# A change to a kernel

A Trainium2 kernel in raw Bass. Each change is traced through the code before it is run; then its result is given, and at the end why.

## The inputs

From the reference program:

~~~python
D_MODEL = 1024
BATCH = 1
SEQ = 512
DEPTH = 1
N_HEADS_A = 8
HEAD_DIM = 64
WIDTH_A = N_HEADS_A * HEAD_DIM
KV_RANK = 128
IDX_HEADS = 8
IDX_DIM = 64
TOPK_MAX = 256
N_HEADS_B = 8
WIDTH_B = N_HEADS_B * HEAD_DIM
BLOCK_Q = 128
N_BUCKETS = 32
MAX_EXACT = N_BUCKETS // 2
MAX_DISTANCE = 128
ATTN_SCALE = HEAD_DIM ** -0.5
IDX_SCALE = (IDX_HEADS ** -0.5) * (IDX_DIM ** -0.5)
N_GROUPS = 4
EXPERTS_PER_GROUP = 8
N_EXPERTS = N_GROUPS * EXPERTS_PER_GROUP
D_EXPERT = 256
TOP_K_INNER = 2
PLE_DIM = 256
EPS = 1e-6
_COLS = [
    ("q_a", WIDTH_A),
    ("c_kv", KV_RANK),
    ("q_idx", IDX_HEADS * IDX_DIM),
    ("k_idx", IDX_DIM),
    ("w_idx", IDX_HEADS),
    ("qkv_b", 3 * WIDTH_B),
    ("gate_a", D_MODEL),
    ("gate_b", D_MODEL),
]
IN_COLS = sum(c for _, c in _COLS)
DEPTH_2 = 2
N_META = 16
N_EVEN = (DEPTH_2 + 1) // 2
N_ODD = DEPTH_2 // 2
LRU_WIDTH = D_MODEL // 2
LRU_HEADS = 4
LRU_HEAD_DIM = LRU_WIDTH // LRU_HEADS
CONV_WIDTH = 4
LRU_C = 8.0
MLA_V = 64
def setup_inputs(seed=0):
    out = dict(first_inputs(seed))
    for name, value in second_inputs(seed + 1).items():
        if name != "x":
            out[name + "_2"] = value
    return out
def setup_inputs(seed=0):
    import zlib
    import numpy as np
    out = dict(_drawn_inputs(seed))
    spreads = {}
    factors = {'kv_norm': 2.809,
     'b_r1': 7.657,
     'b_r2': 6.272,
     'ple_norm': 5.872,
     'ev_conv_b_2': 27.248,
     'ev_b_rg_a_2': 200.0,
     'ev_b_rg_x_2': 200.0,
     'ev_q_norm_g_2': 8.0,
     'ev_kv_norm_g_2': 8.0,
     'ev_w_rg_a_2': 32.384,
     'ev_lru_lambda_2': 23.232,
     'ev_conv_w_2': 8.0,
     'ev_w_rg_x_2': 8.0}
    for name, (base, spread) in spreads.items():
        noise = np.random.default_rng([zlib.crc32(name.encode()), seed]).standard_normal(out[name].shape)
        drawn = base * np.exp(spread * noise) if base else spread * noise
        out[name] = jnp.asarray(drawn.astype(out[name].dtype))
    for name, factor in factors.items():
        out[name] = (out[name] * factor).astype(out[name].dtype)
    return out
~~~

## The kernel

This version passes the check below. Parts that the changes do not touch are left out, as marked.

~~~python
import math
from contextlib import ExitStack, contextmanager
import numpy as np
import concourse.bass as bass
from concourse import mybir
F32 = mybir.dt.float32
F32R = mybir.dt.float32r
ALU = mybir.AluOpType
ACT = mybir.ActivationFunctionType
AX = mybir.AxisListType.X
ds = bass.ds
P = 128
D = 1024
DT = D // P
SEQ = 512
# ... lines 16 to 18 left out
QT = SEQ // P
HEADS = 8
HD = 64
PAIRS = HEADS // 2
# ... lines 23 to 52 left out
for _n, _at in enumerate((3, 5, 8, 10, 13, 15, 18, 20)):
    MOE_ORDER.insert(_at, [EXPERTS + x for x in (2 * _n, 2 * _n + 1) if x < EXTRA])
MOE_COLUMN = [pair[0] // 2 for pair in MOE_ORDER]
PART = 2048
# ... lines 57 to 63 stand in the diff
        MOE_LOADS += [(_n, side, j) for j in range(2) for side in range(len(MOE_ORDER[_n]))]
        GATE_UP_DONE.append(len(MOE_LOADS))
# ... lines 66 to 68 left out
LOAD_AT = {load: at for at, load in enumerate(MOE_LOADS)}
EMPTY = 4096
N_USES = N_CHUNKS
SLOTS = 8
def use_of(name):
    names = [n for n, _ in CHUNKS]
    return sum(k for n, k in CHUNKS[:names.index(name)])
# ... lines 76 to 88 left out
        self.base, self.local, self.per, self.i = {}, {}, {}, None
    def value(self, name, back=0):
        at = self.base.get(name, 0) + self.local.get(name, 0) - back
        return at if self.i is None or not self.per.get(name) else self.i * self.per[name] + at
    def count(self, name, k=1):
        assert self.i is None or name in self.per, name
        self.local[name] = self.local.get(name, 0) + k
    def next(self, name, k=1):
        self.count(name, k)
        return self.value(name)
# ... lines 99 to 104 left out
        self.local, self.per = {}, per
# ... lines 106 to 112 left out
        self.local, self.per = {}, {}
def build(nc, a):
    ctx = ExitStack()
    with ctx:
        def sb(name, shape):
            return ctx.enter_context(nc.sbuf_tensor(name, shape, F32))
        with nc.sbuf_tensor("area", [P, 34688], F32) as AREA:
            pass
        with nc.sbuf_tensor("before_mixed", [P, 12672], F32), \
                nc.sbuf_tensor("mixed_high", [P, 16, SEQ], F32R) as YH, \
                nc.sbuf_tensor("mixed_low", [P, RET_HEADS * 5, 512], F32R) as YL:
            pass
        with nc.sbuf_tensor("before_branch", [P, 1024], F32), nc.sbuf_tensor("branch_parts", [P, 20, SEQ], F32R) as BRANCH:
            pass
        PARTS = ctx.enter_context(nc.sbuf_tensor("parts", [P, 34688], F32R))
        X = sb("residual", [P, DT, T2])
        with nc.sbuf_tensor("normed", [P, DT, T2], F32) as HN:
            pass
        HN_PARTS = ctx.enter_context(nc.sbuf_tensor("normed_parts", [P, DT * T2], F32R))
        with nc.sbuf_tensor("weights", [P, SLOTS, D], F32) as RING:
            pass
        RING_LOW = ctx.enter_context(nc.sbuf_tensor("weights_low", [P, SLOTS, D], F32R))
# ... lines 135 to 137 left out
        ps = ctx.enter_context(nc.psum_tensor("ps", [P, 8, 512], F32))
        IDENT, ONES, FLIP, NTRI, NONES = (CM[:, j] for j in range(5))
        MEAN = NONES
        def area(off, *shape):
            n = int(np.prod(shape))
            assert off + n <= 34688, (off, n)
            v = AREA[:, off:off + n]
            if len(shape) == 2:
                v = v.rearrange("p (a b) -> p a b", a=shape[0])
            if len(shape) == 3:
                v = v.rearrange("p (a b c) -> p a b c", a=shape[0], b=shape[1])
            return v
        CKV, KI = area(0, SEQ), area(512, SEQ)
# ... lines 151 to 157 stand in the diff
        SCORES = [area(o, P * (t + 1)) for t, o in enumerate(SCORE_OFF)]
        MASKS = [area(o + 1280, P * (t + 1)) for t, o in enumerate(SCORE_OFF)]
# ... lines 160 to 165 left out
        MERGED = area(7168, DT, SEQ)
# ... lines 167 to 172 left out
        WROUT = area(0, DT, 36)
# ... lines 174 to 176 left out
        BR = area(288, QT, 36)
# ... lines 178 to 183 left out
        TABLE = area(1024, 12, EXPERTS)
# ... lines 185 to 222 left out
        def part(off, *shape):
            v = PARTS[:, off:off + int(np.prod(shape))]
            return v.rearrange("p (a b) -> p a b", a=shape[0]) if len(shape) == 2 else v
        XH, XL = part(0, DT, N2), part(4224, DT, N2)
        FH, FL = part(12544, 16, N2), part(20992, 16, N2)
        XH1, XL1 = part(0, DT, SEQ), part(4096, DT, SEQ)
        FH1, FL1 = part(12800, 16, SEQ), part(20992, 16, SEQ)
        IN_MLP = [[part(8448 + D * j, D) for j in range(4)], None]
        ODD_AT = [33664, 32640]
        if use_of("odout") % 2:
            ODD_AT.reverse()
# ... lines 234 to 239 stand in the diff
        IN_WOUT = [[part(3072 + D * j, D) for j in range(2)], None]
        XHE, XLE = HN_PARTS[:, :].rearrange("p (a b) -> p a b", a=DT), part(17436, DT, N2)
        YHE, LATE = XHE, BRANCH[:, :, :].rearrange("p a b -> p (a b)")
        YLE = [LATE[:, at + N2 * j:at + N2 * j + N2] for at in (0, 5276) for j in range(PAIRS)]
        PH, PL = part(24448, DT, SEQ), part(28544, DT, SEQ)
        IN_PLE = [[part(32640 + D * j, D) for j in range(2)], None]
        IN_EVEN = [[part(21660 + D * j, D) for j in range(2)], None]
# ... lines 247 to 253 stand in the diff
        def high_slot(n, place):
            return EARLY[n] if n in EARLY else place[0][n % len(place[0])]
# ... lines 256 to 263 left out
        def square(i, v):
            return (HA if v < 2 else RK[:, :, B1])[:, 2 * i + v % 2]
        names = """consts norm_sq norm_sum norm_sd norm_out ctr act_ops dve_ops pool_ops
            tile_done act_evac dve_evac chunk_begun rel_done rel_sb rel_used score_sum score_cut score_mask
            bias_vec bias_dram bias_rows bias_flip small_in logits smax expd diag tr pt o_done o_evac staged
            z_done soft sp sp_masked c_done a_raw a_masked merged flip_done
            route_done route_ev route_e rank_done table_in table_rows table iota_in gate_on sg
# ... lines 271 to 277 stand in the diff
        x_in = [ctx.enter_context(nc.semaphore(f"x_in{j}")) for j in range(4)]
        y_in = [ctx.enter_context(nc.semaphore(f"y_in{t}")) for t in range(QT)]
        gathered, scattered = [S["gathered0"], S["gathered1"]], [S["scattered0"], S["scattered1"]]
        token_rows = nc.dram_tensor("token_rows", (SEQ, D), F32, kind="Internal")
        pair_rows = nc.dram_tensor("pair_rows", (PAIRED, D), F32, kind="Internal")
        bias_scratch = nc.dram_tensor("bias_scratch", (HEADS, BIAS_W), F32, kind="Internal")
        B1 = slice(META, T2)
        XA, HA = X[:, :, B1], HN[:, :, B1]
# ... lines 286 to 293 left out
        def _(sp):
# ... lines 295 to 297 left out
            def load(slot, chunk):
                sp.dma_start(RING[:, slot:slot + 1, :],
                             a["weights"][chunk].rearrange("a p n -> p a n")).then_inc(chunk_full[slot], 16)
# ... lines 301 to 303 left out
            def refill(use, chunk, back=0):
                sp.wait_ge(S["chunk_begun"], back + use - SLOTS + 2)
# ... lines 306 to 313 left out
            stream(SLOTS, PLE_AT, 0)
            def load_part(at):
# ... lines 316 to 323 left out
                else:
                    x = window - EXPERTS
                    first = sp.value_load(WTAB[:, x:x + 1], min_val=0, max_val=PARTS_EACH * (EXPERTS - 1))
                    filled = sp.value_load(WTAB[:, 16 + x:17 + x], min_val=0, max_val=1)
# ... lines 328 to 337 stand in the diff
            sp.wait_ge(S["act_evac"], 30 + 2 * QT)
            sp.dma_start(token_rows.ap().rearrange("(t p) d -> p t d", p=P), HTOK).then_inc(S["rows_out"], 16)
# ... lines 340 to 350 left out
            stream(PLE_AT + SLOTS - 1, N_USES, 0)
# ... lines 352 to 356 left out
        def _(pe):
            w = Counts(pe)
            mm = nc.tensor.matmul
            chunk = {"base": 0, "local": 0, "i": None, "per": 0}
# ... lines 361 to 371 left out
            def take():
                n = chunk["base"] + chunk["local"]
                chunk["local"] += 1
                fill = n // SLOTS + 1
                if chunk["i"] is not None:
                    fill = chunk["i"] * (chunk["per"] // SLOTS) + fill
                pe.wait_ge(chunk_full[n % SLOTS], fill * 16)
                return RING[:, n % SLOTS, :].rearrange("p (k c) -> p k c", k=DT)
            def take_parts(place):
                n = chunk["base"] + chunk["local"]
                chunk["local"] += 1
                pe.wait_ge(S["w_lo"], w.next("w_lo"))
                return [x.rearrange("p (k c) -> p k c", k=DT) for x in (high_slot(n, place), RING_LOW[:, n % SLOTS])]
            def begun(ins):
                ins.then_inc(S["chunk_begun"], 1)
# ... lines 387 to 410 left out
            def linear_split(high, low, place):
                b = bank()
                wh, wl = take_parts(place)
# ... lines 414 to 426 left out
            def body():
# ... lines 428 to 475 left out
                for m in range(4):
                    wh, wl = (x.rearrange("p k c -> p (k c)") for x in take_parts(IN_FIRST))
# ... lines 478 to 495 left out
                for t in range(QT):
                    b = bank()
                    if t == 0:
                        begun(mm(ps[:, b, 0:256], CKV[:, 0:P], wv[:, 0:256], start=True, stop=True))
# ... lines 500 to 506 left out
                pe_stick()
# ... lines 508 to 513 stand in the diff
                    for side, (high, low) in enumerate(((QAH, QAL), (QBH, QBL))):
                        for k in range(PAIRS):
                            if n == 0 and side:
                                pe.wait_ge(S["x_hi"], w.next("x_hi"))
                                pe.wait_ge(S["x_lo"], w.next("x_lo"))
                            for x in (high, low):
                                ins = mm(ps[:, b + side], wh[:, PAIRS * side + k], x[:, k], start=k == 0 and x is high, stop=False)
                                if k == side == 0 and x is high:
                                    begun(ins)
                    for side, high in enumerate((QAH, QBH)):
                        for k in range(PAIRS):
                            ins = mm(ps[:, b + side], wl[:, PAIRS * side + k], high[:, k], start=False, stop=k == PAIRS - 1)
                    ins.then_inc(S["tile_done"], 1)
                w.count("merged", DT)
                begin_stage("dve_evac")
                for n in range(DT):
                    wh, wl = take_parts(IN_WOUT)
                    b = bank()
                    for k in range(DT):
                        if n == 0:
                            pe.wait_ge(S["x_hi"], w.next("x_hi"))
                            pe.wait_ge(S["x_lo"], w.next("x_lo"))
# ... lines 536 to 542 left out
                pe.wait_ge(S["wr_in"], w.next("wr_in", 32))
# ... lines 544 to 547 left out
                ins.then_inc(S["route_t"], 1)
                pe.wait_ge(S["route_c"], 1)
# ... lines 550 to 605 left out
                for n in range(8):
# ... lines 607 to 620 left out
                    else:
                        wh, wl = take_parts(IN_PLE)
# ... lines 623 to 699 left out
            def even_pair():
                banks = [2 * bank() for _ in range(2)]
                pair = [take_parts(IN_MLP) for _ in range(2)]
                for side in range(2):
                    for c in range(2):
                        wh, wl = pair[c]
# ... lines 706 to 734 left out
            def linear2_parts(chunks, high, low, place=IN_MLP):
                b = 2 * bank()
                for m in range(chunks):
                    wh, wl = take_parts(place)
# ... lines 739 to 748 left out
            def linear_parts(chunks, high, low, place=IN_MLP, first=META):
                b = 2 * bank()
                for m in range(chunks):
                    wh, wl = take_parts(place)
# ... lines 753 to 913 left out
            def values(i):
                banks = {}
                for m in range(4):
                    wh, wl = (x.rearrange("p k c -> p (k c)") for x in take_parts(IN_ODD))
# ... lines 918 to 928 left out
            def pe_retention():
# ... lines 930 to 950 left out
                def sums(i):
                    pe.wait_ge(S["sq_added"], 3 * i + 3)
                    mm(ps[:, 7], ONES, square(i, 0), start=True, stop=True).then_inc(S["norm_sum"], 1)
                def mix(n, m):
                    wh, wl = take_parts(IN_ODD)
                    for k in range(DT):
                        kt = DT * m + k
                        if n == 0:
                            pe.wait_ge(S["y_lo"], kt + 1)
# ... lines 960 to 965 left out
                pe.wait_ge(S["roped"], 1)
# ... lines 967 to 996 left out
            def pe_dsa():
                units = [(i, t) for i in range(PAIRS) for t in range(QT)]
                def logits(u):
# ... lines 1000 to 1002 left out
                    for h in range(2):
                        r = slice(HD * h, HD * h + HD)
                        ins = mm(ps[:, 2 * (u % 2) + h, 0:P * (t + 1)], QA[r, i, P * t:P * t + P], KA[r, i, 0:P * (t + 1)],
                                 start=True, stop=True)
                    ins.then_inc(S["logits"], 1)
                def gate(u):
                    if u % 2 == 0:
# ... lines 1010 to 1020 stand in the diff
                    i, t = units[u]
                    if u:
# ... lines 1023 to 1029 left out
                def values(u):
# ... lines 1031 to 1036 left out
                                     VA[:, k, P * i + HD * h:P * i + HD * h + HD], PT[u % 2][:, h, P * k:P * k + P],
                                     start=k == 0, stop=k == t)
# ... lines 1039 to 1044 stand in the diff
                        logits(u + 1)
                    gate(u)
# ... lines 1047 to 1053 left out
            def pe_stick():
# ... lines 1055 to 1073 left out
                def values(u):
# ... lines 1075 to 1078 left out
                    for h in range(2):
                        ins = mm(ps[HD * h:HD * h + HD, 6, P * t:SEQ], VB[:, t, P * i + HD * h:P * i + HD * h + HD],
# ... lines 1081 to 1095 stand in the diff
                z(0)
                z(1)
                for u in range(n):
                    gate(u)
# ... lines 1100 to 1164 left out
        def _(act):
# ... lines 1166 to 1186 left out
            def body():
# ... lines 1188 to 1191 left out
                for t in range(DT):
                    if t % 2 == 0:
                        act.wait_ge(x_in[t // 2], 16)
                    fn(HA[:, t], XA[:, t], ACT.Square).then_inc(S["norm_sq"], 1)
# ... lines 1196 to 1199 left out
                for t in range(DT):
                    act.wait_ge(S["norm_out"], w.next("norm_out"))
                    fn(HH[:, t], HA[:, t], ACT.Copy).then_inc(S["x_hi"], 1)
# ... lines 1203 to 1214 left out
                fn(BVEC[:, 0:BIAS_W // 2], ps[0:HEADS, 6, 0:BIAS_W // 2], ACT.Copy)
                fn(BVEC[:, BIAS_W // 2:], ps[0:HEADS, 5, 0:BIAS_W // 2], ACT.Copy).then_inc(S["bias_dram"], 1)
                for n, (t, h) in enumerate((t, h) for t in range(1, QT) for h in range(HEADS)):
# ... lines 1218 to 1222 left out
                for h in range(HEADS):
                    act.wait_ge(S["flip_done"], w.next("flip_done"))
                    fn(BIAS[:, h], ps[:, 4 + h % 2], ACT.Copy).then_inc(S["bias_flip"], 1)
# ... lines 1226 to 1233 stand in the diff
                    evac(KA[:, j], bank(j))
                for t in range(QT):
# ... lines 1236 to 1240 left out
                first, last = use_of("merge"), use_of("wout")
                high(first, place=IN_MERGE, slots=-1)
                act.wait_ge(S["o_evac"], 8)
                for k in range(PAIRS):
# ... lines 1245 to 1251 stand in the diff
                        high(first + 2 + n, place=IN_MERGE)
                high(last, place=IN_WOUT)
                act.wait_ge(S["tile_done"], w.next("tile_done", DT))
                for n in range(DT):
                    act.wait_ge(S["merged"], w.next("merged"))
                    fn(merged_high(n), MERGED[:, n], ACT.Copy).then_inc(S["x_hi"], 1)
                for n in (1, 2, 3):
                    high(last + n, place=IN_WOUT, slots=-1)
# ... lines 1260 to 1262 left out
                for n in range(DT):
                    act.wait_ge(S["dve_evac"], w.next("dve_evac"))
                    fn(HA[:, n], XA[:, n], ACT.Square).then_inc(S["norm_sq"], 1)
# ... lines 1266 to 1268 left out
                act.wait_ge(S["route_t"], 1)
                fn(LOGITS_T[0:36], ps[0:36, 5], ACT.Copy)
                fn(LOGITS_T[64:100], ps[64:100, 5], ACT.Copy).then_inc(S["route_c"], 1)
# ... lines 1272 to 1277 left out
                def tokens(n):
                    act.wait_ge(S["xt_done"], 2 * n + 1)
                    fn(XW[n % 2][:, 0:4], ps[:, 6].rearrange("p (k c) -> p k c", k=4), ACT.Copy).then_inc(S["xw_evac"], 1)
# ... lines 1281 to 1283 left out
                def outputs(n):
# ... lines 1285 to 1287 left out
                    fn(YW[n % 2][:, 0:512], ps[:, 4], ACT.Copy).then_inc(S["y_evac"], 1)
# ... lines 1289 to 1299 left out
                for t in range(QT):
                    act.wait_ge(y_in[t], 16)
                    fn(YT[:, t, 0:D], YT[:, t, 0:D], ACT.Copy, scale=SMALL[:, 272 + t:273 + t]).then_inc(S["y_scaled"], 1)
# ... lines 1303 to 1307 left out
                for t in range(DT):
                    act.wait_ge(S["norm_out"], w.next("norm_out"))
                    fn(PH[:, t], HA[:, t], ACT.Copy).then_inc(S["x_hi"], 1)
# ... lines 1311 to 1462 left out
            def act_mla():
                def exponentials(h):
                    for j, (c, kw) in enumerate(TOK2):
                        n, width = 5 * h + j, T2 - max(c, META)
                        act.wait_ge(S["mla_s"], 2 + n)
                        if j == 0 and h >= 2:
                            act.wait_ge(S["mla_o"], h - 1)
                        fn(WIDE[h % 2][0:kw, RSC_OFF[j]:RSC_OFF[j] + width], ps[0:kw, n % 5, 0:width], ACT.Exp,
                           scale=MLA_SCALE).then_inc(S["mla_p"], 1)
                def inverse(h):
                    mine, other = (slice(0, HD), slice(HD, P)) if h % 2 == 0 else (slice(HD, P), slice(0, HD))
                    act.wait_ge(S["mla_o"], h + 1)
                    if h >= 2:
                        act.wait_ge(S["mla_y"], h - 1)
                    step(fn(RD[mine], ps[other, 5 + h % 2], ACT.Ln))
                    fn(RD[mine], RD[mine], ACT.Exp, scale=-1.0).then_inc(S["mla_d"], 1)
                act.wait_ge(S["mla_s"], 1)
                fn(WIDE_META[0:META], ps[0:META, 7, 0:P], ACT.Exp, scale=MLA_SCALE).then_inc(S["mla_p"], 1)
                def rounded(t, done):
                    act.wait_ge(S["lru_done" if t < PAIRS else "mla_y"], done)
                    fn(YHE[:, t], Y2[:, t], ACT.Copy).then_inc(S["x_hi"], 1)
                exponentials(0)
                for h in range(1, HEADS):
# ... lines 1486 to 1490 left out
                    if h == 3:
                        act.wait_ge(S["mla_ym"], 1)
# ... lines 1493 to 1496 left out
                    if h == 1:
                        act.wait_ge(S["mla_om"], 1)
                        step(fn(RD_META[0:HD], ps[HD:P, 7, P:P + HD], ACT.Ln))
                        step(fn(RD_META[HD:P], ps[0:HD, 7, P + HD:2 * P], ACT.Ln))
                        fn(RD_META, RD_META, ACT.Exp, scale=-1.0).then_inc(S["mla_dm"], 1)
# ... lines 1502 to 1506 left out
                for j in range(4, 8):
                    high(use_of("evout") + j, slots=-1)
            def act_dsa():
# ... lines 1510 to 1518 left out
                def copy(u):
                    keys = P * (units[u][1] + 1)
                    act.wait_ge(S["tr"], w.next("tr"))
# ... lines 1522 to 1534 stand in the diff
            def act_stick():
                units = [(i, t) for i in range(PAIRS) for t in reversed(range(QT))]
# ... lines 1537 to 1551 left out
                def outputs(i):
                    act.wait_ge(S["o_done"], w.next("o_done"))
                    fn(QB[:, i], ps[:, 6], ACT.Copy).then_inc(S["o_evac"], 1)
                soft(0)
                soft(1)
                for u in range(n):
# ... lines 1558 to 1563 stand in the diff
            def act_lru():
                for j in range(4):
                    act.wait_ge(S["lru_r"], w.next("lru_r"))
# ... lines 1567 to 1572 left out
                for j in range(4):
                    step(fn(Y2[:, j], LRU_T[:, j], ACT.Ln, bias=1.0))
                    fn(Y2[:, j], Y2[:, j], ACT.Exp, scale=-1.0).then_inc(S["lru_t"], 1)
                for j in range(4):
                    act.wait_ge(S["lru_r"], w.next("lru_r"))
                    fn(LRU_T[:, j], LRU_T[:, j], ACT.Sqrt).then_inc(S["lru_t"], 1)
                nc.scalar.preload_act_table_set("natural_log_exp_and_others")
            def layer_norm(kind, l):
# ... lines 1581 to 1588 left out
                if parts is not None:
                    for t in range(DT):
                        act.wait_ge(S["norm_out"], w.next("norm_out"))
                        fn(parts[:, t], h[:, t], ACT.Identity, bias=vec(f"ln_{kind}_b", 8 * l + t)).then_inc(S["x_hi"], 1)
# ... lines 1593 to 1596 left out
            def high(n, i=None, place=IN_MLP, slots=None):
                turn, back = n // SLOTS + 1, (slots or len(place[0])) - 2
                act.wait_ge(chunk_full[n % SLOTS], (turn if i is None else i + turn) * 16)
                if slots is None or slots > 0:
                    act.wait_ge(S["chunk_begun"], n - back if i is None else i * SLOTS + n - back)
                fn(high_slot(n, place), RING[:, n % SLOTS], ACT.Copy).then_inc(S["w_hi"], 1)
            def mlp(l):
# ... lines 1604 to 1606 left out
                for half in range(2):
                    with w.loop(2, tile_done=8, dve_evac=8) as i:
                        for j in range(8):
# ... lines 1610 to 1612 left out
                            if l:
                                fn(HA[:, j], ps[:, 2 * (j % 4)], ACT.Relu).then_inc(S["act_evac"], 1)
# ... lines 1615 to 1634 left out
        def _(dve):
# ... lines 1636 to 1662 left out
            def layer_norm(kind, l):
# ... lines 1664 to 1678 left out
                if parts:
                    dve.wait_ge(S["norm_out"], w.value("norm_out"))
                    for t in range(DT):
                        high, low = (p[:, t] for p in parts)
                        dve.wait_ge(S["x_hi"], w.next("x_hi"))
                        v.scalar_tensor_tensor(out=low, in0=h[:, t], scalar=vec(f"ln_{kind}_b", 8 * l + t), in1=high,
                                               op0=ALU.add, op1=ALU.subtract).then_inc(S["x_lo"], 1)
            def body():
# ... lines 1687 to 1690 left out
                for t in range(DT):
                    dve.wait_ge(S["x_hi"], w.next("x_hi"))
                    v.tensor_tensor(HL[:, t], HA[:, t], HH[:, t], ALU.subtract).then_inc(S["x_lo"], 1)
# ... lines 1694 to 1726 left out
                for k in range(PAIRS):
                    dve.wait_ge(S["x_hi"], w.next("x_hi"))
                    v.tensor_tensor(QBL[:, k], QB[:, k], QBH[:, k], ALU.subtract).then_inc(S["x_lo"], 1)
                v.tensor_scalar(MEAN, NONES, -1.0 / D, None, ALU.mult)
                for n in range(DT):
# ... lines 1732 to 1739 stand in the diff
                for n in range(DT):
                    dve.wait_ge(S["tile_done"], w.next("tile_done"))
                    accumulate(XA[:, n], ps[:, n % 4], 1.0)
                    total(n, HA, SEQ, "norm_sq", 8 + 1 + n + 1)
                dve.wait_ge(S["dve_evac"], w.next("dve_evac", 16 + 16))
                rms(8, SEQ, "ffn_norm", lambda t: XA[:, t], lambda t: HA[:, t])
                router()
                dve_moe()
                rms(8, SEQ, "ple_norm", lambda t: XA[:, t], lambda t: HA[:, t])
                for t in range(DT):
                    dve.wait_ge(S["x_hi"], w.next("x_hi"))
                    v.tensor_tensor(PL[:, t], HA[:, t], PH[:, t], ALU.subtract).then_inc(S["x_lo"], 1)
# ... lines 1752 to 1760 left out
                for t in range(DT):
                    dve.wait_ge(S["x_hi"], w.next("x_hi"))
                    v.tensor_tensor(XLE[:, t], X[:, t], XHE[:, t], ALU.subtract).then_inc(S["x_lo"], 1)
# ... lines 1764 to 1772 left out
                for x, at in ((HN, META), (RK, 0)):
                    for h in range(RET_HEADS):
# ... lines 1775 to 1782 left out
                        if at == 0 and h == RET_HEADS - 1:
                            ins.then_inc(S["roped"], 1)
# ... lines 1785 to 1787 left out
                def decay(i, tiles):
                    for j in tiles:
# ... lines 1790 to 1792 left out
                        if turn == 10:
                            dve.wait_ge(S["decay_in"], 16)
                        v.tensor_tensor(RSC[i % 2][0:kw, KEYS_AT[j]:KEYS_AT[j] + T2 - first], ps[0:kw, turn % 3, 0:T2 - first],
                                        DECAY[0:kw, i, first - c:T2 - c], ALU.mult).then_inc(S["ret_s"], 1)
                def gated(i, n):
                    dve.wait_ge(S["ret_used"], 4 * i + n + 1)
# ... lines 1799 to 1802 left out
                    v.tensor_tensor(square(i, 0), square(i, 0), square(i, n), ALU.add).then_inc(S["sq_added"], 1)
# ... lines 1804 to 1807 left out
                        v.tensor_tensor(ROT[i % 2][:, n], ROT[i % 2][:, n], R[:, 0:SEQ], ALU.mult).then_inc(S["ret_y"], 1)
                def low(i, tiles):
                    for n in tiles:
                        dve.wait_ge(S["y_hi"], 4 * i + n + 1)
                        v.tensor_tensor(YL[:, 5 * i + n], ROT[i % 2][:, n], YH[:, 4 * i + n], ALU.subtract).then_inc(S["y_lo"], 1)
# ... lines 1813 to 1843 left out
            def mlp(l):
                first = META if l else 0
                high, rest = (FH1, FL1) if l else (FH, FL)
                for half in range(2):
                    with w.loop(2, act_evac=8, dve_ops=16) as i:
                        for n in range(8):
# ... lines 1850 to 1853 left out
                            v.tensor_tensor(rest[:, at], f, high[:, at], ALU.subtract).then_inc(S["dve_evac"], 1)
# ... lines 1855 to 1870 left out
            def dve_dsa():
# ... lines 1872 to 1885 left out
                def scale(u):
# ... lines 1887 to 1889 left out
                    for h in range(2):
                        probs = EX[u % 2][:, h, 0:keys]
# ... lines 1892 to 1898 stand in the diff
                        largest(u + 1)
                    scale(u)
# ... lines 1901 to 1906 stand in the diff
                for u, (i, t) in enumerate(units):
                    width = SEQ - P * t
                    dve.wait_ge(S["soft"], w.next("soft"))
# ... lines 1910 to 1920 stand in the diff
                step(v.tensor_reduce(run, eq, AX, ALU.max))
# ... lines 1922 to 1926 left out
            def router():
# ... lines 1928 to 1935 left out
                dve.wait_ge(S["wr_in"], w.next("wr_in", 32))
# ... lines 1937 to 1940 left out
                v.tensor_tensor(sh, g, bc(gm, 4, 4), ALU.subtract).then_inc(S["route_e"], 1)
# ... lines 1942 to 1952 left out
                v.tensor_tensor(diff, m2, m1, ALU.subtract).then_inc(S["route_e"], 1)
# ... lines 1954 to 1966 left out
                cnt, extra, last, first, one, far, base, t1, t2 = (TABLE[:, j] for j in range(9))
# ... lines 1968 to 2016 left out
            def dve_moe():
# ... lines 2018 to 2020 left out
                def hidden(n):
# ... lines 2022 to 2053 left out
            def dve_even():
# ... lines 2055 to 2074 left out
                v.tensor_tensor(KPE, KPE, KPW, ALU.add).then_inc(S["k_rope"], 1)
# ... lines 2076 to 2097 left out
                    v.tensor_scalar(RA[:, j], RA[:, j], sp8[:, j:j + 1], None, ALU.mult).then_inc(S["lru_r"], 1)
# ... lines 2099 to 2105 left out
                    v.tensor_scalar(LRU_T[:, j], LRU_T[:, j], 2.0 ** -116, None, ALU.max).then_inc(S["lru_r"], 1)
# ... lines 2107 to 2111 left out
                    v.tensor_tensor(Y2[:, j], Y2[:, j], PG[:, j], ALU.mult).then_inc(S["lru_done"], 1)
# ... lines 2113 to 2127 left out
                def left(tiles):
                    for t in tiles:
                        dve.wait_ge(S["x_hi"], w.next("x_hi"))
                        v.tensor_tensor(YLE[t], Y2[:, t], YHE[:, t], ALU.subtract).then_inc(S["x_lo"], 1)
                for j in range(4):
                    recurrence(j)
                for h in range(HEADS):
                    mine = slice(HD * (h % 2), HD * (h % 2) + HD)
                    dve.wait_ge(S["mla_d"], h + 1)
                    v.tensor_tensor(Y2[mine, 4 + h // 2, META:], ps[mine, 5 + h % 2], RD[mine], ALU.mult).then_inc(S["mla_y"], 1)
                    if h == 1:
                        dve.wait_ge(S["mla_dm"], 1)
# ... lines 2140 to 2143 left out
                        ins.then_inc(S["mla_ym"], 1)
# ... lines 2145 to 2153 left out
        def _(pool):
# ... lines 2155 to 2163 left out
            def body():
# ... lines 2165 to 2167 left out
                for n in range(2, 8):
                    low(n, IN_FIRST)
# ... lines 2170 to 2177 left out
                for t in range(1, QT):
                    pool.wait_ge(S["rel_used"], w.next("rel_used", HEADS))
# ... lines 2180 to 2185 stand in the diff
                def mask_p(u):
                    i, t = u // QT, QT - 1 - u % QT
                    pool.wait_ge(S["sp"], w.next("sp"))
                    g.nop(nofuse=True)
                    keep(SPP[i % 2][:, :, SP_OFF[t]:SP_OFF[t] + P], BEFORE, 0.0).then_inc(S["sp_masked"], 1)
# ... lines 2191 to 2201 left out
                first, last = use_of("merge"), use_of("wout")
                for n in range(2):
                    low(first + n, IN_MERGE)
                for n in range(DT):
                    if n < DT - 2:
                        low(first + 2 + n, IN_MERGE)
# ... lines 2208 to 2214 stand in the diff
                pool.dma_start(IOTA, a["iota"]).then_inc(S["iota_in"], 16)
                pool.wait_ge(S["merged"], w.next("merged", DT))
# ... lines 2217 to 2250 left out
                g.memset(PREC[:, :, 0:3], 0.0).then_inc(S["pad_zero"], 1)
                g.memset(VO[:, :, :].rearrange("p a (b c d) -> p (a b) c d", b=PAIRS, c=3)[:, :, 1], 1.0).then_inc(S["mla_ones"], 1)
# ... lines 2253 to 2262 left out
                pool.wait_ge(S["mla_ones"], 1)
                pool.wait_ge(S["gelu_in"], w.next("gelu_in", 2))
                g.memset(KT2[96:97], 1.0).then_inc(S["mla_ones"], 1)
                pool.wait_ge(S["mla_ones"], 2)
                gelu(2, 13)
                gelu(3, 1)
                for j in range(4):
                    pool.wait_ge(S["gelu_th"], w.next("gelu_th"))
                    step(g.tensor_scalar(GELU[:, j], GELU[:, j], 0.5, 0.5, ALU.mult, ALU.add))
                    g.tensor_tensor(PG[:, j], PG[:, j], GELU[:, j], ALU.mult).then_inc(S["gelu_done"], 1)
# ... lines 2273 to 2288 left out
            def low(n, place):
                pool.wait_ge(S["w_hi"], w.next("w_hi"))
                g.tensor_tensor(RING_LOW[:, n % SLOTS], RING[:, n % SLOTS], high_slot(n, place), ALU.subtract).then_inc(S["w_lo"], 1)
# ... lines 2292 to 2316 left out
    for at in range(0, P, 32):
# ... lines 2318 to 2328 left out
def layout(i):
# ... lines 2330 to 2382 left out
    b_router = np.concatenate([i["b_r1"][0], i["b_r2"][0].reshape(-1)])
    out = dict(x=tiles(i["x"][0]), meta=tiles(i["meta_tokens_2"]), p=tiles(i["p"][0, 0]), weights=weights, experts=experts.reshape(-1, P, PART),
               vecs=np.concatenate([col(v) for v in vecs], 1), w_idx=rows(widx), w_router=rows(router),
               b_router=np.broadcast_to(b_router, (P, QT, 36)), rel_bias=i["rel_bias"])
# ... lines 2387 to 2398 left out
~~~

## The check

Each version is built for the chip and then run in the instruction-level simulator with its race detector on. The run must end, and the outputs must be finite and agree with the reference within bounds. A version can fail by a data race, a semaphore race, a deadlock, NaN or inf, wrong values, a read of memory that it has not written, or a refusal by the build. The simulator fills memory that was never written with NaN and refuses most reads of bytes that still belong to an earlier tile. The race detector takes semaphore waits and drains, with what follows from them, as order. Queue order serves between TensorE's matmuls and transposes, except in the row-tile case below; on another engine it does not order a compute instruction's write after an earlier compute instruction's read, whatever the distance. It also counts as data races, when nothing orders them, two engines on one PSUM bank and 32-partition quadrant, reads included; two matmuls from different row tiles of one tiling mode into one bank and quadrant; and two Pool instructions in which different Q7 cores both read or both write the same 16 partitions, the cores being counted from each operand's start partition. A wait on an engine's compute instruction covers its earlier compute instructions. Most reads of SBUF or PSUM bytes last written under another tensor's name are refused, padding included.

## Change 1, to the kernel above

~~~diff
--- before.py
+++ after.py
@@ -57,7 +57,7 @@
 PARTS_EACH = 3
 PART_AT = 6016
 PART_SLOTS = 14
-PART_ORDER = [7, 8, 9, 10, 11, 12, 13, 3, 4, 5, 6, 0, 1, 2]
+PART_ORDER = [3, 7, 11, 12, 13, 4, 5, 6, 8, 9, 10, 0, 1, 2]
 MOE_LOADS, GATE_UP_DONE, DOWN_DONE = [], [], []
 for _n in range(MOE_PAIRS + 1):
     if _n < MOE_PAIRS:
@@ -151,7 +151,7 @@
         QA, QI = area(1024, PAIRS, SEQ), area(3072, PAIRS, SEQ)
         QB, KB = area(5120, PAIRS, SEQ), area(7168, PAIRS, SEQ)
         VB = area(9216, QT, SEQ)
-        GATES = area(11264, 16, SEQ)
+        GATE_A, GATE_B = area(15360, DT, SEQ), area(23552, DT, SEQ)
         KA, VA = area(19456, PAIRS, SEQ), area(21504, QT, SEQ)
         BIAS = area(23552, HEADS, SEQ)
         SCORE_OFF = [27648 + o for o in (0, 128, 384, 768)]
@@ -234,6 +234,10 @@
         IN_ODD = [[part(off, D) for off in ODD_AT], None]
         HH, HL = part(11264, DT, SEQ), part(15360, DT, SEQ)
         IN_FIRST = [[part(20480 + D * j, D) for j in range(2)], None]
+        HL_KEPT = HN_PARTS[:, 0:DT * SEQ].rearrange("p (a b) -> p a b", a=DT)
+        IN_GATES = [[part(3072 + D * j, D) for j in range(2)], None]
+        IN_STICK = [[part(0, D), part(32768, D)], None]
+        STICK_AT = use_of("gates") + DT
         QAL, QAH, QBL, ML = (BRANCH[:, a:b] for a, b in ((0, 4), (4, 8), (8, 12), (12, 20)))
         QBH = HN_PARTS[:, 2048:4096].rearrange("p (a b) -> p a b", a=PAIRS)
         IN_MERGE = [[HN_PARTS[:, D * j:D * j + D] for j in ((0, 1) if use_of("wout") % 2 == 0 else (1, 0))], None]
@@ -247,7 +251,8 @@
         EVOUT_AT = [0, 3136] + [13212 + D * j for j in range(6)]
         def merged_high(k):
             return BRANCH[:, k if k < 4 else 4 + k]
-        EARLY = {use_of("odqk") + 2 + j: part(D * j, D) for j in range(2)}
+        EARLY = {n: IN_GATES[0][n % 2] for n in (STICK_AT, STICK_AT + 1)}
+        EARLY.update({use_of("odqk") + 2 + j: part(D * j, D) for j in range(2)})
         EARLY.update({n: IN_MERGE[0][n % 2] for n in range(use_of("wout"), use_of("wout") + 2)})
         EARLY.update({use_of("evout") + j: part(at, D) for j, at in enumerate(EVOUT_AT)})
         XHO, XLO = part(4224, DT, N2), part(8448, DT, N2)
@@ -271,7 +276,7 @@
             placed found rows_known rows_out cleared gathered0 gathered1 xt_done xw_evac part_used
             hid ht_done hid_t dn_done y_evac scattered0 scattered1 y_sum y_scaled
             p_in meta_in out_done ln_cent ln_out c2_in c3_in hot_in bvec_out wr_in route_x lam_exp gelu_in gelu_th
-            gelu_done xq w_hi w_lo x_hi x_lo lru_t pad_zero lru_x lru_r lru_done hidden mla_ones q_ready k_rope k_ready m_rows m_in mla_s mla_p mla_o mla_om mla_d mla_dm mla_y mla_ym ret_s ret_used ret_o ret_y decay_in sum_part roped y_hi y_lo route_t route_c sq_added""".split()
+            gelu_done xq w_hi w_lo x_hi x_lo lru_t pad_zero lru_x lru_r lru_done hidden mla_ones q_ready k_rope k_ready m_rows m_in mla_s mla_p mla_o mla_om mla_d mla_dm mla_y mla_ym ret_s ret_used ret_o ret_y decay_in sum_part hl_kept g_lo roped y_hi y_lo route_t route_c sq_added""".split()
         S = {n: ctx.enter_context(nc.semaphore(n)) for n in names}
         chunk_full = [ctx.enter_context(nc.semaphore(f"chunk_full{s}")) for s in range(SLOTS)]
         part_full = [ctx.enter_context(nc.semaphore(f"part_full{s}")) for s in range(PART_SLOTS)]
@@ -328,10 +333,10 @@
                     sp.dma_start(slot, a["experts"][ds(first + j, 1)].rearrange("a p n -> p (a n)"),
                                  cond=filled).then_inc(full, 16)
             sp.wait_ge(S["o_evac"], 8)
-            for at in range(7):
+            for at in range(5):
                 load_part(at)
             sp.wait_ge(S["merged"], DT)
-            for at in range(7, 11):
+            for at in range(5, 11):
                 load_part(at)
             for u in range(PLE_AT, PLE_AT + SLOTS - 1):
                 refill(u, slice(u, u + 1))
@@ -508,6 +513,7 @@
                 if w.counted("o_evac"):
                     pe.wait_ge(S["o_evac"], w.value("o_evac"))
                 begin_stage("dve_evac", 4)
+                pe.wait_ge(S["x_hi"], w.next("x_hi", PAIRS))
                 pe.wait_ge(S["x_lo"], w.next("x_lo", PAIRS))
                 for n in range(DT):
                     (wh, wl), b = take_parts(IN_MERGE), 2 * bank()
@@ -1010,11 +1016,12 @@
                         if u:
                             pe.wait_ge(S["dve_evac"], w.value("dve_evac"))
                         w.count("dve_evac")
-                        gate.wt = take()
+                        gate.wh, gate.wl = take_parts(IN_GATES)
                     for k in range(4 * (u % 2), 4 * (u % 2) + 4):
-                        ins = mm(ps[:, 7], gate.wt[:, k], HA[:, k], start=k == 0, stop=k == DT - 1)
-                        if k == 0:
-                            begun(ins)
+                        for j, (wt, x) in enumerate(((gate.wh, HH), (gate.wl, HH), (gate.wh, HL_KEPT))):
+                            ins = mm(ps[:, 7], wt[:, k], x[:, k], start=k == j == 0, stop=k == DT - 1 and j == 2)
+                            if k == j == 0:
+                                begun(ins)
                     if u % 2:
                         ins.then_inc(S["tile_done"], 1)
                 def transposed(u):
@@ -1039,6 +1046,7 @@
                     if t == QT - 1:
                         ins.then_inc(S["o_done"], 1)
                 n = len(units)
+                pe.wait_ge(S["hl_kept"], DT)
                 logits(0)
                 for u in range(n):
                     if u + 1 < n:
@@ -1081,15 +1089,23 @@
                                  SPA[u % 2][:, h, 0:SEQ - P * t], start=t == QT - 1, stop=True, skip_group_check=True)
                     if t == 0:
                         ins.then_inc(S["o_done"], 1)
+                def gate_parts(u):
+                    if u < 2:
+                        return take_parts(IN_STICK)
+                    n = chunk["base"] + chunk["local"]
+                    chunk["local"] += 1
+                    pe.wait_ge(S["g_lo"], w.next("g_lo"))
+                    return [x.rearrange("p (k c) -> p k c", k=DT) for x in (high_slot(n, IN_STICK), RING_LOW[:, n % SLOTS])]
                 def gate(u):
                     if u % 2 == 0:
                         pe.wait_ge(S["dve_evac"], w.value("dve_evac"))
                         w.count("dve_evac")
-                        gate.wt = take()
+                        gate.wh, gate.wl = gate_parts(u)
                     for k in range(4 * (u % 2), 4 * (u % 2) + 4):
-                        ins = mm(ps[:, 7], gate.wt[:, k], HA[:, k], start=k == 0, stop=k == DT - 1)
-                        if k == 0:
-                            begun(ins)
+                        for j, (wt, x) in enumerate(((gate.wh, HH), (gate.wl, HH), (gate.wh, HL_KEPT))):
+                            ins = mm(ps[:, 7], wt[:, k], x[:, k], start=k == j == 0, stop=k == DT - 1 and j == 2)
+                            if k == j == 0:
+                                begun(ins)
                     if u % 2:
                         ins.then_inc(S["tile_done"], 1)
                 n = len(units)
@@ -1226,8 +1242,12 @@
                 for n, out in enumerate([x[:, j] for x in (QA, QB, KB) for j in range(4)]):
                     evac(out, bank(n), scale=QK_SCALE if n < 8 else 1.0)
                     high(n + 8, place=IN_FIRST, slots=-1)
+                for t in range(DT):
+                    fn(HL_KEPT[:, t], HL[:, t], ACT.Copy).then_inc(S["hl_kept"], 1)
                 for n in (20, 21):
                     high(n, place=IN_FIRST)
+                for n in range(2):
+                    high(use_of("gates") + n, place=IN_GATES, slots=-1)
                 for t in range(QT):
                     evac(VB[:, t], bank(t))
                 for j in range(PAIRS):
@@ -1245,7 +1265,7 @@
                     fn(QBH[:, k], QB[:, k], ACT.Copy).then_inc(S["x_hi"], 1)
                 high(first + 1, place=IN_MERGE, slots=-1)
                 for n in range(DT):
-                    for x in (GATES[:, n], GATES[:, DT + n]):
+                    for x in (GATE_A[:, n], GATE_B[:, n]):
                         ins = fn(x, x, ACT.Sigmoid)
                     ins.then_inc(S["gate_on"], 1)
                     if n < DT - 2:
@@ -1522,13 +1542,14 @@
                     fn(PT[u % 2][:, :, 0:keys], ps[:, 4:6, 0:keys], ACT.Copy).then_inc(S["pt"], 1)
                 def outputs(i):
                     act.wait_ge(S["o_done"], w.next("o_done"))
-                    fn(QAH[:, i], ps[:, 6], ACT.Copy)
                     fn(QA[:, i], ps[:, 6], ACT.Copy).then_inc(S["o_evac"], 1)
                 exponentials(0)
                 for u in range(n):
                     if u + 1 < n:
                         exponentials(u + 1)
                     copy(u)
+                    if u and u % 2 == 0:
+                        high(use_of("gates") + 1 + u // 2, place=IN_GATES)
                     if u and u % QT == 0:
                         outputs(u // QT - 1)
                 outputs(PAIRS - 1)
@@ -1558,6 +1579,10 @@
                     if u + 2 < n:
                         soft(u + 2)
                     weights(u)
+                    if u % 2 == 0 and u < n - 2:
+                        high(STICK_AT + 1 + u // 2, place=IN_STICK)
+                    if u % 2 and u >= 7 and u < 15:
+                        fn(QAH[:, (u - 7) // 2], QA[:, (u - 7) // 2], ACT.Copy).then_inc(S["x_hi"], 1)
                     if u and u % QT == 0:
                         outputs(u // QT - 1)
                 outputs(PAIRS - 1)
@@ -1732,8 +1757,8 @@
                     dve.wait_ge(S["tile_done"], w.next("tile_done"))
                     dve.wait_ge(S["gate_on"], w.next("gate_on"))
                     b = 2 * (n % 4)
-                    v.tensor_tensor(GATES[:, n], GATES[:, n], ps[:, b], ALU.mult)
-                    v.tensor_tensor(GATES[:, DT + n], GATES[:, DT + n], ps[:, b + 1], ALU.mult).then_inc(S["dve_evac"], 1)
+                    v.tensor_tensor(GATE_A[:, n], GATE_A[:, n], ps[:, b], ALU.mult)
+                    v.tensor_tensor(GATE_B[:, n], GATE_B[:, n], ps[:, b + 1], ALU.mult).then_inc(S["dve_evac"], 1)
                 for n in range(DT):
                     dve.wait_ge(S["x_hi"], w.next("x_hi"))
                     v.tensor_tensor(ML[:, n], MERGED[:, n], merged_high(n), ALU.subtract).then_inc(S["x_lo"], 1)
@@ -1892,7 +1917,7 @@
                         v.tensor_scalar(probs, probs, st[:, 6 + h:7 + h], None, ALU.mult).then_inc(S["diag"], 1)
                 def gate_out(j):
                     dve.wait_ge(S["tile_done"], w.next("tile_done"))
-                    v.tensor_copy(GATES[:, j], ps[:, 7]).then_inc(S["dve_evac"], 1)
+                    v.tensor_copy(GATE_A[:, j], ps[:, 7]).then_inc(S["dve_evac"], 1)
                 largest(0)
                 for u in range(n):
                     if u + 1 < n:
@@ -1901,6 +1926,8 @@
                     if u % 2:
                         gate_out(u // 2)
                 w.count("o_done", PAIRS)
+            def n_highs(n):
+                return n - 2 + 1 - (1 if n > use_of("ukuv") else 0)
             def dve_stick():
                 units = [(i, t) for i in range(PAIRS) for t in reversed(range(QT))]
                 dve.wait_ge(S["o_evac"], w.next("o_evac", 4))
@@ -1910,11 +1937,18 @@
                     v.scalar_tensor_tensor(out=SPP[i % 2][:, :, SP_OFF[t]:SP_OFF[t] + width],
                                            in0=ps[:, 2 * (u % 3):2 * (u % 3) + 2, 0:width], scalar=0.0,
                                            in1=SPT[u % 2][:, :, 0:width], op0=ALU.max, op1=ALU.add).then_inc(S["sp"], 1)
-                    if u % QT == 2:
-                        v.tensor_tensor(QAL[:, i], QA[:, i], QAH[:, i], ALU.subtract).then_inc(S["x_lo"], 1)
+                    if u % 2 and u < 15:
+                        n = STICK_AT + 1 + u // 2
+                        dve.wait_ge(S["w_hi"], n_highs(n))
+                        v.tensor_tensor(RING_LOW[:, n % SLOTS], RING[:, n % SLOTS], high_slot(n, IN_STICK), ALU.subtract)\
+                            .then_inc(S["g_lo"], 1)
+                    if u % 2 == 0 and u >= 8:
+                        dve.wait_ge(S["x_hi"], w.next("x_hi"))
+                        k = (u - 8) // 2
+                        v.tensor_tensor(QAL[:, k], QA[:, k], QAH[:, k], ALU.subtract).then_inc(S["x_lo"], 1)
                     if u % 2:
                         dve.wait_ge(S["tile_done"], w.next("tile_done"))
-                        v.tensor_copy(GATES[:, DT + u // 2], ps[:, 7]).then_inc(S["dve_evac"], 1)
+                        v.tensor_copy(GATE_B[:, u // 2], ps[:, 7]).then_inc(S["dve_evac"], 1)
             def first_of(eq, onehot, run):
                 n = eq.shape[2]
                 step(v.tensor_tensor(eq, eq, FALLING[:, 0:n].unsqueeze(1).to_broadcast([P, QT, n]), ALU.mult))
@@ -2180,6 +2214,9 @@
                     keep(SCORES[t][:, P * t:P * t + P], CAUSAL, LOW).then_inc(S["score_cut"], 1)
                 for n in range(8, 22):
                     low(n, IN_FIRST)
+                for n in range(use_of("gates"), STICK_AT + 1):
+                    low(n, IN_GATES)
+                w.count("w_hi", DT - 1)
                 pool.wait_ge(S["o_evac"], w.next("o_evac", PAIRS))
                 pool.dma_start(WROUT, a["w_router"]).then_inc(S["wr_in"], 16)
                 pool.dma_start(BR, a["b_router"]).then_inc(S["wr_in"], 16)
@@ -2208,7 +2245,7 @@
                     if n == DT - 2:
                         low(last, IN_WOUT)
                     pool.wait_ge(S["dve_evac"], w.next("dve_evac"))
-                    g.tensor_tensor(MERGED[:, n], GATES[:, n], GATES[:, DT + n], ALU.add).then_inc(S["merged"], 1)
+                    g.tensor_tensor(MERGED[:, n], GATE_A[:, n], GATE_B[:, n], ALU.add).then_inc(S["merged"], 1)
                 for n in range(1, DT):
                     low(last + n, IN_WOUT)
                 pool.wait_ge(S["dve_evac"], w.next("dve_evac", DT))
~~~

### Trace

1. Hunks in order.
- PART_ORDER: expert slots are refilled in a new order; the constants are unchanged.
- GATES (11264..19456) becomes GATE_A 15360..19456 and GATE_B 23552..27648.
- New names: HL_KEPT is HN_PARTS 0..4096, IN_GATES is PARTS 3072..5120, IN_STICK is PARTS 0..1024 and 32768..33792. STICK_AT is added.
- EARLY: chunks STICK_AT and STICK_AT+1 go to IN_GATES.
- Semaphores hl_kept and g_lo are added.
- SP: five part loads after o_evac 8, then six after merged.
- PE: x_hi wait for 4 before merge; the gates in pe_dsa and pe_stick become three matmuls per k into bank 7; wait hl_kept 8.
- ACT: eight HL copies, highs for the gate chunks, QAH copies moved into act_stick.
- DVE: gate copies renamed, g_lo lows, QAL moved to u = 8, 10, 12, 14.
- Pool: lows for gates..STICK_AT, `w.count("w_hi", DT - 1)`, and the final add renamed.

2. Part loads after o_evac 8. Slot s starts at 6016 + 2048s, if PART_AT is the base. Slots 3, 7, 11, 12, 13 give 12160..14208, 20352..22400, 28544..30592, 30592..32640 and 32640..34688. GATE_A and GATE_B are avoided. Slot 3 lies over HH, whose last reader is gate(15). Does o_evac 8 cover gate(15)? The loop calls `gate(u)` and the last o_done comes from values, whose place in the loop is partly unprinted. Nothing visible contradicts it.

3. HL_KEPT. ACT writes `fn(HL_KEPT[:, t], HL[:, t], ACT.Copy)` over the bytes of HA. The HA readers printed ahead of it are ACT's own HH copies and DVE's `v.tensor_tensor(HL[:, t], HA[:, t], HH[:, t], ...)`. ACT has by then evacuated PE products that needed x_lo, so those reads are ordered. PE waits `pe.wait_ge(S["hl_kept"], DT)` = 8 before logits(0). The name read, HN_PARTS, is the name written. GATE_A then overwrites HL only after tile_done, which follows the hl_kept wait. Closed.

4. IN_GATES over QI (3072..5120). The first two highs use slots=-1, so there is no chunk_begun wait. Could PE still read QI? ACT's loop over t = 1..3 and 8 heads comes earlier, and its body is not printed. If it evacuates the index scores, as rel_done and rel_used suggest, ACT has already seen the last QI read. No fault is shown.

5. Chunk counts in DSA. With G = use_of("gates"), ACT makes G and G+1 early, then G+1+u//2 at u = 2, 4, ..., 14, which is G+2..G+8 = STICK_AT. That is nine highs. Pool runs `range(use_of("gates"), STICK_AT + 1)`, nine lows. PE takes eight in DSA and one in stick through `if u < 2: return take_parts(IN_STICK)`. At u = 2 ACT waits chunk_begun G+2, meaning G+1 begun, which gate(2) provides. No cycle appears.

6. Chunk counts in stick. ACT at u = 0, 2, ..., 12 makes STICK_AT+1..STICK_AT+7, seven. DVE at u = 1, 3, ..., 13 makes the same seven lows with g_lo 1..7. PE at u = 2, ..., 14 waits g_lo 1..7. Pool skips seven w_hi, matching `w.count("w_hi", DT - 1)`. The counts agree.

7. Where do these seven highs land? STICK_AT+1 is in EARLY, so it goes to IN_GATES. STICK_AT+2..STICK_AT+7 use `IN_STICK[0][n % 2]`, three in each of part(0, D) and part(32768, D). Bytes at PARTS 0..1024 are therefore certainly written by ACT at some even u between 2 and 12 of act_stick.

8. Who else owns 0..1024 at that time? CKV and KI (0..1024) are dead after the VA products and scores. But `WROUT = area(0, DT, 36)` is 0..288 and `BR = area(288, QT, 36)` is 288..432. AREA and PARTS are both 34688 wide; AREA is released before PARTS is allocated, so they share addresses.

9. When are they filled? Pool does `pool.wait_ge(S["o_evac"], w.next("o_evac", PAIRS))` and then `pool.dma_start(WROUT, a["w_router"]).then_inc(S["wr_in"], 16)` and the same for BR. Is the awaited value 4 or 8? Some Pool lines before it are unprinted, but mask_p follows it on the same queue and gives sp_masked, needed inside stick. A value of 8 would need the last stick output before any mask, which could not proceed. So the value is 4: the end of DSA, just before stick.

10. Is the DMA ordered before ACT's write to part(0, D)? Its completion is only in wr_in, and the printed waits on it are PE's `pe.wait_ge(S["wr_in"], w.next("wr_in", 32))` after wout and the router's on DVE, both after stick. ACT's high waits chunk_full and chunk_begun. Anything ACT learns through sp_masked says only that Pool passed the issue; the Trainium skill's DMA page ("DMA: Bandwidth & Descriptors") says that data is known to have landed only at the full completion increment. The reverse order is absent too, because Pool waits only for o_evac 4, before these highs. Two writers of 0..432 are unordered.

11. The consequence without a detector: ACT's three gate weight chunks would overwrite WROUT and BR, which nothing rewrites in the printed lines. The router would later read bytes last written under PARTS. That refusal or wrong routing comes after the race.

12. Remaining places. GATE_B over BIAS is first written at stick u = 1; BIAS may be a DSA operand, and its readers are unprinted. Part(32768) depends on unprinted stick buffers. PSUM bank 7 keeps one accumulation group: start only at k = 0, j = 0, stop at k = 7, j = 2; the tile is copied by DVE after tile_done, and PE waits dve_evac before the next. QAH: ACT writes k = 0..3 at u = 7, 9, 11, 13, and DVE waits x_hi at u = 8, 10, 12, 14. Then QBH's four x_hi bring PE's extra `w.next("x_hi", PAIRS)` into step. These close as far as printed.

13. Ranking: the unordered router DMA against ACT's writes to part(0, D) is present on every schedule and is met in stick, before the router's read. The forecast is a data race.

Verdict before the run: it fails with a data race (chance of passing: 5 in 100).

### Result

The version failed with a data race.

~~~text
RaceCondition: Single-core race (core 0)
WRITE(parts) without proper synchronization with prior op WRITE(area) that updates wr_in to 16, but this WRITE only waited on wr_in >= 0. The prior op is SDMA packets on SWDGE queue 0 (qPoolDynamic) engines 0,1,2,3,4,5,6,7,8,9,10,11,12,13,14,15 (#5 on engine 0).
Prior Instruction I-17722 :  PL DMACopy wait:S[o_evac]>=4 out=[dt.float32@area_set:[[34688, 128], [1, 288]]] in=[dt.float32@in_w_router_set:[[288, 128], [1, 288]]] queue=qPoolDynamic mode=Copy oob_is_err=True cce_op=AluOpType.bypass single_packet=False ant_dge_precooked=False  update:S[wr_in]+=16
Current Instruction I-12496 : ACT Activation wait:S[chunk_begun]>=34 out=[dt.float32r@parts_set:[[34688, 128], [1, 1024]]] in=[dt.float32@weights_set+2048:[[8192, 128], [1, 1024]], 0, 1, 0] func=ActivationFunctionType.Copy  update:S[w_hi]++1
~~~

## Trying a fix

Steps 8 to 10 found it: I-17722 fills WROUT on wr_in after o_evac>=4, and I-12496 writes part(0, D) waiting only for chunk_begun>=34. A repair must put WROUT and BR after stick's gate reads; Pool's last merge dve_evac wait does that without needing new space.

~~~diff
--- before.py
+++ after.py
@@ -2219,6 +2219,4 @@
                 w.count("w_hi", DT - 1)
                 pool.wait_ge(S["o_evac"], w.next("o_evac", PAIRS))
-                pool.dma_start(WROUT, a["w_router"]).then_inc(S["wr_in"], 16)
-                pool.dma_start(BR, a["b_router"]).then_inc(S["wr_in"], 16)
                 def mask_p(u):
                     i, t = u // QT, QT - 1 - u % QT
@@ -2247,4 +2245,6 @@
                     pool.wait_ge(S["dve_evac"], w.next("dve_evac"))
                     g.tensor_tensor(MERGED[:, n], GATE_A[:, n], GATE_B[:, n], ALU.add).then_inc(S["merged"], 1)
+                pool.dma_start(WROUT, a["w_router"]).then_inc(S["wr_in"], 16)
+                pool.dma_start(BR, a["b_router"]).then_inc(S["wr_in"], 16)
                 for n in range(1, DT):
                     low(last + n, IN_WOUT)
~~~

The merge dve_evac follows PE's tile_done, hence every gate read, and DVE's w_hi waits cover ACT's writes. Both DMAs then follow stick and restore 0..432 under AREA. They still add 32 to wr_in, and PE asks for it only after wout, so no cycle appears. The remaining risk is a fault hidden behind this one: unprinted users of 432..1024, stick buffers near 32768, or BIAS readers. Passing is likelier than not. Chance of passing: 77 in 100.

The patched version passed the check.

The pass confirms that the reported race is gone and that the check finds no second fault behind it (a chip run was not made). The patch cures the fault: both loads now follow the last reader of the scratch. It gives up their overlap with stick and the merge. That is later than needed, since Pool's first merge `dve_evac` wait would already serve. The named risks in left-out lines did not show. The try's sentence that a repair must put `WROUT` and `BR` after stick's gate reads is too strict: placing either the scratch or the two router buffers on other free bytes would also serve.

## Why change 1 failed

The rule that decides the case is on the Trainium skill's DMA page: only the full completion increment shows that DMA data has landed. The message shows that ACT waited for none of it. Such a wait alone would have ended the race, but ACT would then have overwritten the loaded router data before its use. Before the change no printed line wrote 0..432 during stick, so the early loads were safe.

A chip would be harmed (not run). If the DMA lands first, gate weights replace the router weights and bias, and no printed line reloads them. If late, it can corrupt a gate weight chunk.

The trace in hindsight. The forecast was right. Steps 7 to 10 decided it, and the message bears them out for `WROUT` (it does not name `BR`), including the awaited value that step 9 had to infer because Pool lines were left out. One sentence of step 12 is false: PE's extra `w.next("x_hi", PAIRS)` is matched by the four new `x_hi` increments of the QAH copies, while QBH's four serve PE's waits under `if n == 0 and side`. The counts still agree, so the forecast does not change.

Steps 2, 3, 4 and 12 rested partly on left-out lines: the place of `values` in the loop, other readers of HA, the last read of QI, and the users of BIAS and of 32768. The patched version passed with those parts unchanged, so the simulator finds no fault there. That pass says nothing about a chip.

To carry over. When scratch for new data is placed over a buffer that looks dead, list every later owner of those bytes and where its load is issued. A prefetching DMA may already be in flight there, and it must be ordered against the scratch. If its data is still needed after the scratch is written, issue it after the scratch's last reader or use other bytes; a wait on its full completion count before the scratch is written orders the two writes but does not keep the data.
